# A change to a kernel

A Trainium2 kernel in Tile. Each change is traced through the code before it is run; then its result is given, and at the end why.

## The inputs

From the reference program:

~~~python
D_MODEL = 1024
BATCH = 1
SEQ = 1024
DEPTH = 2
HEAD_DIM = 64
GRID_W = 64
Q_BLOCK = 128
ROPE_THETA = 10000.0
EPS = 1e-6
FORGET_FLOOR = 1e-6
A_HEADS = 6
A_KV_HEADS = 2
B_HEADS = 6
B_QK_DIM = HEAD_DIM // 2
C_HEADS = 4
C_KEY_DIM = 64
C_VAL_DIM = 64
C_CHUNK = 64
A_WIDTH = A_HEADS * HEAD_DIM
B_WIDTH = B_HEADS * HEAD_DIM
C_WIDTH = C_HEADS * C_VAL_DIM
MIX_WIDTH = A_WIDTH + B_WIDTH + C_WIDTH
IN_SIZES = [A_HEADS * HEAD_DIM, A_KV_HEADS * HEAD_DIM, A_KV_HEADS * HEAD_DIM,
            B_HEADS * 2 * B_QK_DIM, B_HEADS * 2 * B_QK_DIM, B_HEADS * HEAD_DIM,
            C_HEADS * C_KEY_DIM, C_HEADS * C_KEY_DIM, C_HEADS * C_KEY_DIM,
            C_HEADS * C_VAL_DIM, C_HEADS * C_VAL_DIM]
IN_TOTAL = sum(IN_SIZES)
D_FF = 4 * D_MODEL
kernel_name = "hymba_style_bidir_hybrid_encoder"
_first_inputs = setup_inputs
_narrow_inputs = setup_inputs
~~~

The reference program's inputs, by name, type and shape:

~~~text
x: float32 [1, 1024, 1024]
c: float32 [1, 1024]
w_mod: float32 [2, 1024, 6144]
b_mod: float32 [2, 6144]
w_in: float32 [2, 1024, 3072]
a_qk_norm: float32 [2, 2, 64]
diff_lambda: float32 [2, 4, 32]
diff_subln: float32 [2, 64]
hgrn_lower_bounds: float32 [2, 256]
hgrn_norm: float32 [2, 64]
w_out: float32 [2, 1024, 1024]
w_ff1: float32 [2, 1024, 4096]
w_ff2: float32 [2, 4096, 1024]
final_norm: float32 [1024]
~~~

## The kernel

This version passes the check below. Parts that the changes do not touch are left out, as marked.

~~~python
import math
from contextlib import ExitStack
import numpy as np
import concourse.bass as bass
import concourse.tile as tile
from concourse import mybir
from concourse._compat import with_exitstack
F32 = mybir.dt.float32
F32R = mybir.dt.float32r
I32 = mybir.dt.int32
AF = mybir.ActivationFunctionType
ALU = mybir.AluOpType
AX = mybir.AxisListType
PSUM = bass.MemoryType.PSUM
DRAM = bass.MemoryType.DRAM
P = 128
D = 1024
S = 1024
KT = D // P
HALF = 512
NFF = 4 * D // P
DEPTH = 2
EPS = 1e-6
FORGET_FLOOR = 1e-6
TINY = 1e-37
CH = 128
NCH = S // CH
LEVELS = (128, 64, 32, 16)
MID = 8
QSCALE = 2.0 ** -24
CSEQ = "fofsffosffsf"
NIN = 3
MB = 3
WAT = 4
LH = 8
OPRE = (3, 4, 5)
DEFER = (True, False)
MODAUX = 0
MACT = ()
OPN = (((0, 3, 6), False, (1, 3, 5)), ((), False, ()))
TAILW = 256
LAG = 99
NEARLY = 2
FINPE = ()
ONPE = ()
LOPOOL = ((), ())
NIP = ()
ZB = 0
FORD = "xawn"
HP = {"C": 1000, "in": 1000, "post": 1000, "start": 3000}
ORDER = """b0 m lm v0 m B00 v1 bk1 m bq1 m bk2 B10 bq2 B20 lb m ff m fb m ci ak aq0 aq1
aq2 m cq0 cg0 cq1 cg1 C A00 A10 A20 A01 A11 A21 B01 B21 B11"""
RAWA = 1
BPOOL = ((1, 1, 1), (1, 1, 1))
MWB = 2
STB = 2
QSTB, KSTB, PB, PTB, T2B, WB, NB, RAWF, WFB = 4, 2, 3, 6, 6, 3, 3, 2, 4
NLEV = len(LEVELS)
SWAP16 = [(i + 16) % 32 for i in range(32)]
T_AQ, T_AK, T_BQ, T_BK, T_CQ, T_CG = 0, 3, 4, 7, 10, 12
G_V0, G_V1, G_FF, G_FB, G_CI = 0, 1, 2, 3, 4
def rope_tables():
    inv = np.float32(10000.0) ** (-np.arange(0, 32, 2, dtype=np.float32) / np.float32(32))
    t = np.arange(S)
    row = (t // 64).astype(np.float32)[:, None] * inv[None, :]
    col = (t % 64).astype(np.float32)[:, None] * inv[None, :]
    one = t.astype(np.float32)[:, None] * inv[None, :]
    out = np.zeros((4, P, S), np.float32)
    for p in range(P):
        sgn = np.float32(-1.0 if (p % 32) < 16 else 1.0)
        a = (row if (p % 64) < 32 else col)[:, p % 16]
        b = one[:, p % 16]
        out[0, p], out[1, p] = np.cos(a), sgn * np.sin(a)
        out[2, p], out[3, p] = np.cos(b), sgn * np.sin(b)
    return out
def halves(L):
    u = np.arange(CH)
    first = u % L < L // 2
    return u[first], u[~first]
def scan_tables():
    r = np.arange(CH)
    kcols, qcols = [], []
    m = np.zeros((2, CH, NLEV + 2, CH), np.float32)
    for i, L in enumerate(LEVELS):
        for u in range(CH):
            bd = (u // L) * L + L // 2
            if u >= bd:
                m[0, (r >= bd) & (r <= u), i, u] = 1
                m[1, (r >= bd) & (r < u), i, u] = 1
            else:
                m[0, (r > u) & (r < bd), i, u] = 1
                m[1, (r >= u) & (r < bd), i, u] = 1
    for u in range(CH):
        bd = (u // MID) * MID + MID // 2
        if u >= bd:
# ... lines 96 to 102 left out
    eye = np.eye(CH, dtype=np.float32)
    scm, sck = [], []
    for d in range(2):
        hv = [halves(L) for L in LEVELS]
        kc = [m[d, :, i, hv[i][d]].T for i in range(NLEV)]
        qc = [m[d, :, i, hv[i][1 - d]].T for i in range(NLEV)]
        scm.append(np.concatenate(kc + [-m[d, :, NLEV]] + qc + [m[d, :, NLEV], m[d, :, NLEV + 1]], 1))
        sck.append(np.concatenate([eye[:, hv[i][d]] for i in range(NLEV)] + [eye], 1))
    tri = np.stack([(r[:, None] > r[None, :]), (r[:, None] < r[None, :])]).astype(np.float32)
# ... lines 112 to 115 left out
    lev[:, NLEV + 1, :] = r[:, None] == r[None, :]
    return np.stack(scm), np.stack(sck), tri, lev
def const_arrays():
    ident = np.eye(P, dtype=np.float32)
# ... lines 120 to 125 left out
    return {
        "cst": np.ascontiguousarray(np.stack([ident, ones, bones])),
        "sel": sel,
        "rope": rope_tables(),
        "scm": m,
        "sct": tri,
        "sck": mk,
        "scl": lev,
    }
@with_exitstack
def tile_hybrid_encoder(ctx: ExitStack, tc: tile.TileContext, I, out, depth=DEPTH, dbg=None):
    nc = tc.nc
    dma = nc.sync.dma_start
    from contextlib import nullcontext
    def hp(k):
        return tc.high_priority(offset=HP[k]) if k in HP else nullcontext()
    nc.scalar.preload_act_table_set("natural_log_exp_and_others")
    dram = ctx.enter_context(tc.tile_pool(name="dram", bufs=1, space=DRAM))
    const = ctx.enter_context(tc.tile_pool(name="const", bufs=1, side="left"))
    psmm = ctx.enter_context(tc.tile_pool(name="psmm", bufs=2, space=PSUM))
    psS = ctx.enter_context(tc.tile_pool(name="psS", bufs=2, space=PSUM))
    psx = ctx.enter_context(tc.tile_pool(name="psx", bufs=2, space=PSUM))
    def mmt():
        return psmm.tile([P, HALF], F32, name="mm", tag="mm")
    def auxt():
        return psx.tile([P, HALF], F32, name="aux", tag="aux")
    def big():
        return psS.tile([P, S], F32, name="S", tag="S")
    cst = const.tile([P, 3, P], F32, name="cst")
    ident, ones, bones = cst[:, 0, :], cst[:, 1, :], cst[:, 2, :]
    sel = const.tile([8, 4, P], F32, name="sel")
    fing = const.tile([P, KT], F32, name="fing")
    modc = [const.tile([P, 48], F32, name=f"modc{l}") for l in range(depth)]
    def load_constants():
        dma(modc[0], I["b_mod"][0])
        dma(sel, I["sel"])
        dma(fing, I["fin"])
        for l in range(1, depth):
            dma(modc[l], I["b_mod"][l])
    def sigmoid_parts(pool, z, n, tag, bufs=None):
        a = pool.tile([P, n], F32, name="sg_a", tag=tag, bufs=bufs)
        nc.scalar.activation(a, z, AF.Abs)
        nc.scalar.activation(a, a, AF.Exp, scale=-1.0)
        nc.scalar.activation(a, a, AF.Ln, bias=1.0)
        nc.vector.scalar_tensor_tensor(a, z, 0.0, a, op0=ALU.min, op1=ALU.subtract)
        return a
    cond = const.tile([P, KT], F32, name="cond")
    cin = const.tile([P, KT], F32, name="cin")
# ... lines 174 to 178 left out
    def modulation(l, pool, pieces, on_act):
        for pc_ in pieces:
            acc = pool.tile([P, HALF], F32, name="macc", tag="macc", bufs=1)
            for kt in range(KT):
                w = pool.tile([P, HALF], F32, name="mw", tag="mw", bufs=MWB)
# ... lines 184 to 198 left out
    def modulation_sums():
        while mod_pending:
            l, pc_, acc = mod_pending.pop(0)
            with hp("mod"):
                ps = (mmt, auxt)[MODAUX]()
                for j in range(4):
                    nc.tensor.matmul(ps[:, j:j + 1], acc[:, j * P:(j + 1) * P], ones[:, 0:1], start=True, stop=True)
            m = modc[l][:, pc_ * 4:pc_ * 4 + 4]
            nc.vector.tensor_add(m, m, ps[:, 0:4])
            if pc_ // 2 in (1, 4):
                nc.vector.tensor_scalar_add(m, m, 1.0)
    mod_pending = []
    def modulation_start(l, pool, hook):
        cw = pool.tile([P, KT, 32], F32, name="cw", tag="cw", bufs=1)
# ... lines 213 to 215 left out
        for j in range(KT):
            w = pool.tile([P, KT, 2 * P], F32, name="mw8", tag="mw8", bufs=MB)
# ... lines 218 to 220 left out
            for kt in range(KT):
                q = 32 * (kt % 4)
                nc.tensor.matmul(ps[q:q + 32, 0:2 * P], cw[:, kt, :], w[:, kt, :], start=kt < 4, stop=kt >= 4)
            rows = pool.tile([P, 2 * P], F32, name="mrow", tag="mrow", bufs=2)
            nc.scalar.copy(rows, ps[:, 0:2 * P])
            pt = auxt()
            for i in range(2):
                nc.tensor.matmul(pt[:, i:i + 1], rows[:, i * P:(i + 1) * P], ones[:, 0:1], start=True, stop=True)
            m = m2[:, :, j:j + 1]
            nc.vector.tensor_add(m, m, pt[:, 0:2].unsqueeze(2))
# ... lines 231 to 233 left out
    def wunit(pool, src):
        if isinstance(pool, list):
            pool.append(pool.pop(0))
            pool = pool[-1]
        raw = pool.tile([P, D], F32, name="w_raw", tag="w_raw", bufs=raw_bufs[0])
        dma(raw, src)
        hi = pool.tile([P, D], F32R, name="w_hi", tag="w_hi")
        nc.scalar.copy(hi, raw)
        lo = pool.tile([P, D], F32R, name="w_lo", tag="w_lo")
        lo_eng[0].tensor_sub(lo, raw, hi.bitcast(F32))
        return hi, lo
    def mm3(ps, wh, wl, ah, al, first, last):
        nc.tensor.matmul(ps, wh, ah, start=first, stop=False)
        nc.tensor.matmul(ps, wh, al, start=False, stop=False)
        nc.tensor.matmul(ps, wl, ah, start=False, stop=last)
    def split(dst_hi, dst_lo, src, eng=None):
        nc.scalar.copy(dst_hi, src)
        (eng or nc.gpsimd).tensor_sub(dst_lo, src, dst_hi.bitcast(F32))
    def rstd_tile(ps, scale, m, y, t, eng, eps=EPS):
        nc.vector.tensor_scalar(m, ps, -0.5 * scale, -0.5 * eps, op0=ALU.mult, op1=ALU.add)
        nc.scalar.activation(y, m, AF.Ln, scale=-2.0)
        nc.scalar.activation(y, y, AF.Exp, scale=-0.5)
        nc.scalar.activation(t, y, AF.Square)
        eng.tensor_mul(t, t, m)
        nc.vector.scalar_tensor_tensor(y, t, 1.5, y, op0=ALU.add, op1=ALU.mult)
        return y
    def norm_tiles(pool):
        return (pool.tile([P, HALF], F32, name="n_acc", tag="n2"), pool.tile([P, HALF], F32, name="n_y", tag="n_y", bufs=1),
                pool.tile([P, HALF], F32, name="n_t2", tag="n2"))
    def norm_stats(pool, xh, pst, sqtag="n2", on_pe=False, cs=slice(0, HALF), tiles=None, pooladd=()):
        if tiles is None:
            acc = pool.tile([P, HALF], F32, name="n_acc", tag="n2")
# ... lines 266 to 268 left out
        for j in range(KT):
            sq = acc
            if j > 0:
                sq = pool.tile([P, HALF], F32, name="n_sq", tag=sqtag, bufs=2 if sqtag == "ffr" else None)[:, cs]
            nc.scalar.activation(sq, xh[j][:, cs], AF.Square)
            if on_pe:
                nc.tensor.matmul(ps, ones, sq, start=j == 0, stop=j == KT - 1)
            elif j > 0:
                (nc.gpsimd if j in pooladd else nc.vector).tensor_add(acc, acc, sq)
        if not on_pe:
            nc.tensor.matmul(ps, ones, acc, start=True, stop=True)
        if tiles is None:
            y = pool.tile([P, HALF], F32, name="n_y", tag="n_y", bufs=1)
            t = pool.tile([P, HALF], F32, name="n_t2", tag="n2")
        return rstd_tile(ps, 1.0 / D, acc, y[:, cs], t[:, cs], nc.vector)
    def norm_out(hpool):
        return [hpool.tile([P, KT, HALF], F32R, name=n, tag="h") for n in ("h_hi", "h_lo")]
    def norm_apply(pool, hpool, xh, y, l, which, inplace, onpool=(), cs=slice(0, HALF), dst=None):
        sh, sc = modc[l][:, 24 * which:24 * which + 8], modc[l][:, 24 * which + 8:24 * which + 16]
        hi, lo = dst or norm_out(hpool)
        for j in range(KT):
            x, h, o = xh[j][:, cs], hi[:, j, cs], lo[:, j, cs]
            t = x if inplace else pool.tile([P, HALF], F32, name="n_t", tag="n2")[:, cs]
# ... lines 292 to 300 left out
    def norm_mod(pool, hpool, xh, l, which, pst, inplace, onpool=(), on_pe=False, pooladd=()):
        return norm_apply(pool, hpool, xh, norm_stats(pool, xh, pst, on_pe=on_pe, pooladd=pooladd), l, which, inplace, onpool)
    def dt_(name, shape):
        return dram.tile(shape, F32, name=name)
# ... lines 305 to 307 left out
    for l in range(depth):
# ... lines 309 to 313 left out
        s.bk = [dt_(f"bk{l}_{j}", [2, P, S]) for j in range(3)]
        s.v = [dt_(f"v{l}_{j}", [P, NCH, 64]) for j in range(8)]
        s.cq = [dt_(f"cq{l}_{j}", [P, S]) for j in range(2)]
        s.cg = [dt_(f"cg{l}_{j}", [P, S]) for j in range(2)]
        s.lf = [dt_(f"lf{l}_{j}", [NCH, P, 2, 4, P]) for j in range(2)]
        s.cv = dt_(f"cv{l}", [NCH, P, 256])
        s.o = [dt_(f"o{l}_{j}", [2, P, S]) for j in range(KT)]
        scr.append(s)
    def proj_feat(h, wts):
        ps = mmt()
        hi, lo = h
        for kt in range(KT):
            wh, wl = wts[0][:, kt * P:(kt + 1) * P], wts[1][:, kt * P:(kt + 1) * P]
            mm3(ps, wh, wl, hi[:, kt, :], lo[:, kt, :], kt == 0, kt == KT - 1)
        return ps
    def proj_tok(hT, units, t0):
        ps = mmt()
        hi, lo = hT[t0 // 4]
        for tt in range(t0, t0 + 2):
            ts = slice((tt % 4) * P, (tt % 4 + 1) * P)
            o = ps[:, (tt - t0) * 256:(tt - t0 + 1) * 256]
            for kt in range(KT):
                uh, ul = units[kt // 4]
                ws = slice((kt % 4) * 256, (kt % 4 + 1) * 256)
                nc.tensor.matmul(o, hi[:, kt, ts], uh[:, ws], start=kt == 0, stop=False)
                nc.tensor.matmul(o, hi[:, kt, ts], ul[:, ws], start=False, stop=False)
                nc.tensor.matmul(o, lo[:, kt, ts], uh[:, ws], start=False, stop=kt == KT - 1)
        return ps
    def rope_store(tp, z, sh, cosT, sinT, hs, dst):
        nc.vector.stream_shuffle(sh, z, SWAP16)
        nc.gpsimd.tensor_mul(sh, sh, sinT[:, hs])
        nc.gpsimd.tensor_mul(z, z, cosT[:, hs])
        nc.gpsimd.tensor_add(z, z, sh)
        hi = tp.tile([P, HALF], F32R, name="r_hi", tag="thi", bufs=2)
        lo = tp.tile([P, HALF], F32R, name="r_lo", tag="tlo", bufs=2)
        split(hi, lo, z)
        dma(dst[0, :, hs], hi.bitcast(F32))
        dma(dst[1, :, hs], lo.bitcast(F32))
    def a_post(tp, pt, ps, gcol, cosT, sinT, half, dst):
        hs = slice(half * HALF, (half + 1) * HALF)
        z = tp.tile([P, HALF], F32, name="z", tag="t2")
        nc.scalar.copy(z, ps)
        sq = tp.tile([P, HALF], F32, name="zsq", tag="t2")
        nc.scalar.activation(sq, z, AF.Square)
        mp = mmt()
        nc.tensor.matmul(mp, bones, sq, start=True, stop=True)
        y = tp.tile([P, HALF], F32, name="zy", tag="t2")
        t = tp.tile([P, HALF], F32, name="zt", tag="t2")
# ... lines 362 to 364 left out
    def b_post(tp, zp, ps, scale, cosT, sinT, half, dst):
        hs = slice(half * HALF, (half + 1) * HALF)
        z = zp.tile([P, HALF], F32, name="z", tag="t2")
        nc.scalar.activation(z, ps, AF.Copy, scale=scale)
        t = tp.tile([P, HALF], F32, name="zt", tag="t2")
        rope_store(tp, z, t, cosT, sinT, hs, dst)
    def v_post(tp, ps, tt, heads, s):
        hd = tp.tile([P, 4, 2, 64], F32, name="v_st", tag="st", bufs=STB)
        nc.scalar.copy(hd.rearrange("p h t c -> p t h c"), ps.rearrange("p (t h c) -> p t h c", t=2, h=4))
        for k, h in enumerate(heads):
            dma(s.v[h][:, tt:tt + 2, :], hd[:, k])
    def sm_scores(qs, ks, sl):
        sp = big()
        for hh in range(2):
            for i, q in enumerate(qs):
                nc.tensor.matmul(sp[:, hh * HALF:(hh + 1) * HALF], q[:, sl], ks[:, hh * HALF:(hh + 1) * HALF],
                                 start=i == 0, stop=i == len(qs) - 1)
        return sp
    def sm_exp(ap, sp, nm, z):
        nc.vector.tensor_reduce(nm, sp, axis=AX.X, op=ALU.max, negate=True)
        p = ap["P"].tile([P, S], F32, name="pr", tag="pr")
        nc.scalar.activation(p, sp, AF.Exp, bias=nm, accum_out=z)
        return p
    def token_rows(ap, rr, func, scale, bank):
        nc.tensor.transpose(bank[0:8, 0:P], rr, ident)
        rt = ap["tp"].tile([8, P], F32, name="rt", tag="rt", bufs=1)
        nc.scalar.activation(rt, bank[0:8, 0:P], func, scale=scale)
        return rt
    def transpose_out(p, pt, qb, engines):
        for g in range(2):
            tp = auxt()
            for j in range(4):
                kt = g * 4 + j
                nc.tensor.transpose(tp[:, j * P:(j + 1) * P], p[:, kt * P:(kt + 1) * P], ident)
            engines[g](pt[g][:, :, qb * P:(qb + 1) * P], tp.rearrange("p (j q) -> p j q", j=4))
    def pv(vt, pts, o, hp):
        ps = auxt()
        for kt in range(KT):
            for c in range(2):
                nc.tensor.matmul(ps[64 * c:64 * c + 64, 0:256], vt[:, kt, :], pts[c][kt // 4][:, kt % 4, :],
                                 start=kt == 0, stop=kt == KT - 1)
        nc.scalar.copy(o[64 * hp:64 * hp + 64, 0:256], ps[0:64, 0:256])
        nc.vector.tensor_copy(o[64 * hp:64 * hp + 64, 256:512], ps[64:128, 0:256])
    def load_v(ap, s, h):
        vt = ap["V"].tile([P, KT, 64], F32, name="vt", tag="vt")
        dma(vt, s.v[h])
        return vt
    def o_store(tp, o, cs, l, row, hq):
        n = 256
        hi = tp.tile([P, n], F32R, name="o_hi", tag="ahi", bufs=1)
        lo = tp.tile([P, n], F32R, name="o_lo", tag="alo", bufs=1)
        split(hi, lo, o[:, cs])
        ds = slice(hq * HALF + cs.start, hq * HALF + cs.stop)
        dma(scr[l].o[row][0, :, ds], hi.bitcast(F32))
        dma(scr[l].o[row][1, :, ds], lo.bitcast(F32))
    def pt_tiles(ap):
        return [ap["PT"].tile([P, 4, 256], F32, name="pt", tag="pt", bufs=PTB) for _ in range(2)]
    def attention_a(ap, l, heads, hq):
        s = scr[l]
        hs = slice(hq * HALF, (hq + 1) * HALF)
        for h in heads:
            g = h // 3
            if ap.get("ag") != (g, hq):
                ap["ag"] = (g, hq)
                ks = ap["kst"].tile([P, S], F32R, name="ks", tag="kst")
# ... lines 430 to 433 left out
            if h % 2 == 0:
                ap["o"] = ap["O"].tile([P, HALF], F32, name="o", tag="o")
                ap["rr"] = ap["sm"].tile([P, 8], F32, name="rr", tag="rr", bufs=2)
# ... lines 437 to 439 left out
            for i in range(2):
                q = ap["qst"].tile([P, HALF], F32R, name="qs", tag="qst")
# ... lines 442 to 445 left out
            for qp in range(2):
                pts.append(pt_tiles(ap))
                for qb in range(2):
                    b = 2 * qp + qb
                    c = (h % 2) * 4 + b
                    col = ap["sm"].tile([P, 4], F32, name="col", tag="col")
# ... lines 452 to 457 left out
            if h % 2 == 1:
# ... lines 459 to 461 left out
                for b in range(4):
                    nc.tensor.matmul(rp[:, b * P:(b + 1) * P], sel[:, b, :], rt, start=True, stop=True)
                nc.vector.tensor_mul(o, o, rp)
                for q in range(2):
                    o_store(ap["tp"], o, slice(q * 256, q * 256 + 256), l, h // 2, hq)
    def attention_b(ap, l, lamc, subg, heads, hq):
        s = scr[l]
        hs = slice(hq * HALF, (hq + 1) * HALF)
        for h in heads:
            if h % 2 == 0:
                ap["o"] = ap["O"].tile([P, HALF], F32, name="o", tag="o")
                ap["rr"] = ap["sm"].tile([P, 8], F32, name="rr", tag="rr", bufs=2)
# ... lines 474 to 476 left out
            for c in range(2):
                r0 = ((2 * h + c) % 4) * 32
                ks = ap["kst"].tile([P, S], F32R, name="ks", tag="kst")
                qs = ap["qst"].tile([P, HALF], F32R, name="qs", tag="qst")
# ... lines 481 to 487 left out
            for qp in range(2):
                pts.append(pt_tiles(ap))
                for qb in range(2):
# ... lines 491 to 493 left out
                    col = ap["sm"].tile([P, 4], F32, name="col", tag="col")
# ... lines 495 to 501 left out
                    nc.vector.scalar_tensor_tensor(r2, z1, lamc, r2, op0=ALU.mult, op1=ALU.mult)
                    if b < BPOOL[hq][h // 2]:
                        nc.scalar.activation(p2, p2, AF.Copy, scale=r2)
                        nc.gpsimd.tensor_add(p1, p1, p2)
                    else:
                        nc.vector.scalar_tensor_tensor(p1, p2, r2, p1, op0=ALU.mult, op1=ALU.add)
                    with hp('ts'):
                        transpose_out(p1, pts[qp], qb, (nc.scalar.copy, nc.scalar.copy))
            with hp('pv'):
                pv(vt, pts, o, h % 2)
            if h % 2 == 1:
                tp = ap["tp"]
                rt = token_rows(ap, rr, AF.Square, math.sqrt(64 * EPS), auxt())
                for q in range(2):
                    cs = slice(q * 256, q * 256 + 256)
                    sq, y, t = [tp.tile([P, 256], F32, name="oq", tag="at1", bufs=3) for _ in range(3)]
                    nc.scalar.activation(sq, o[:, cs], AF.Square)
                    mp = auxt()
                    for i in range(2):
                        bs = slice(i * P, (i + 1) * P)
                        nc.tensor.matmul(mp[:, bs], sel[:, 2 * q + i, :], rt, start=True, stop=False)
                        nc.tensor.matmul(mp[:, bs], bones, sq[:, bs], start=False, stop=True)
                    rstd_tile(mp[:, 0:256], 1.0 / 64, sq, y, t, nc.gpsimd, 0.0)
                    nc.vector.scalar_tensor_tensor(o[:, cs], o[:, cs], subg, y, op0=ALU.mult, op1=ALU.mult)
                    o_store(tp, o, cs, l, 3 + h // 2, hq)
    def silu_store(tp, ps, half, dst, scale):
        hs = slice(half * HALF, (half + 1) * HALF)
        z = tp.tile([P, HALF], F32, name="z", tag="t2")
        nc.scalar.copy(z, ps)
        a = sigmoid_parts(tp, z, HALF, "t2")
        nc.scalar.activation(a, a, AF.Exp)
        nc.vector.scalar_tensor_tensor(z, z, scale, a, op0=ALU.mult, op1=ALU.mult)
        dma(dst[:, hs], z)
    def gates_store(tp, ps, tt, d, s, lb, lolb):
        n = HALF
        z = tp.tile([P, n], F32, name="z", tag="t2")
        nc.scalar.copy(z, ps)
        a = sigmoid_parts(tp, z, n, "t2")
        def two(t):
            return t.rearrange("p (t c) -> p t c", t=2)
        def bc(t):
            return t.unsqueeze(1).to_broadcast([P, 2, 256])
        nc.vector.tensor_add(two(a), two(a), bc(lolb))
        nc.vector.tensor_sub(z, a, z)
        nc.scalar.activation(a, a, AF.Exp)
        nc.vector.tensor_add(two(a), two(a), bc(lb))
        nc.vector.tensor_scalar_max(a, a, FORGET_FLOOR)
        nc.scalar.activation(a, a, AF.Ln)
        for i, t in enumerate((a, z)):
            st = tp.tile([P, 2, 2, 2, P], F32R, name="g_st", tag="st", bufs=STB)
            src = t.rearrange("p (t r c) -> p t r c", t=2, r=2)
            split(st[:, :, :, 0, :], st[:, :, :, 1, :], src)
            for pr in range(2):
                dma(s.lf[pr][tt:tt + 2, :, d, 2 * i:2 * i + 2, :].rearrange("t p k c -> p t k c"),
                    st.bitcast(F32)[:, :, pr, :, :])
    def scan_c(cf, cp, l, hgain, fronts_done):
        s = scr[l]
        NC = I["scm"].shape[2]
        NK = I["sck"].shape[2]
        LB = 64 * NLEV
        def rounded(name, src, n):
            t = cf.tile([P, 2, n], F32R, name=name, tag=name, bufs=1)
            for d in range(2):
                ld = cf.tile([P, n], F32, name="c_ld", tag="lf2")
                dma(ld, src[d])
                nc.vector.tensor_copy(t[:, d, :], ld)
            return t
        scm = rounded("scm", I["scm"], NC)
        sck = rounded("sck", I["sck"], NK)
        sct = rounded("sct", I["sct"], P)
        idr = sck[:, 0, NK - P:]
        onr = cf.tile([P, 2], F32R, name="onr", tag="onr", bufs=1)
        nc.vector.tensor_copy(onr, ones[:, 0:2])
        scl = cp.tile([P, NLEV + 2, P], I32, name="scl", tag="scl", bufs=1)
        dma(scl, I["scl"])
        st = cp.tile([P, 2, 2, NCH, P], F32, name="st", tag="st", bufs=1)
        nc.gpsimd.memset(st.rearrange("p a b c e -> p (a b c e)"), 0.0)
        dg = cp.tile([P, 2, 2, P], F32, name="dg", tag="dg", bufs=1)
        nc.gpsimd.memset(dg.rearrange("p a b t -> p (a b t)"), 0.0)
        for i in range(NCH - 1):
            ch = (i, NCH - 1 - i)
            lf = cf.tile([P, 2, 2, 4, P], F32R, name="lf1", tag="lf2")
            vv = cp.tile([P, 2, 2, P], F32, name="vv1", tag="vp2")
            for d in range(2):
                for pr in range(2):
                    dma(lf.bitcast(F32)[:, d, pr, :, :], s.lf[pr][ch[d], :, d, :, :])
                dma(vv[:, d, :, :], s.cv[ch[d]].rearrange("p (a b) -> p a b", a=2))
            es = mmt()
            tot = mmt()
            for d in range(2):
                o = es[:, d * 256:(d + 1) * 256]
                for k in range(4):
                    nc.tensor.matmul(o, sct[:, d, :] if k < 2 else idr, lf[:, d, :, k, :], start=k == 0, stop=k == 3)
            for d in range(2):
                for pr in range(2):
                    for hl in range(2):
                        nc.tensor.matmul(tot[:, (2 * d + pr) * 2:(2 * d + pr) * 2 + 2], lf[:, d, pr, hl, :], onr,
                                         start=hl == 0, stop=hl == 1)
            ex = cf.tile([P, 2, 2, P], F32, name="ex1", tag="ex1", bufs=2)
            nc.scalar.activation(ex.rearrange("p a b c -> p (a b c)"), es, AF.Exp)
            lam = cf.tile([P, 8], F32, name="lam1", tag="lam1")
            nc.scalar.activation(lam, tot[:, 0:8], AF.Exp)
            up = mmt()
            for d in range(2):
                for pr in range(2):
                    nc.tensor.matmul(up[:, (2 * d + pr) * P:(2 * d + pr + 1) * P], ex[:, d, pr, :], vv[:, d, pr, :],
                                     start=True, stop=True)
            for d in range(2):
                nx = ch[d] + 1 if d == 0 else ch[d] - 1
                for pr in range(2):
                    for b in range(2):
                        bs = slice(64 * b, 64 * b + 64)
                        u = up[bs, (2 * d + pr) * P + 64 * b:(2 * d + pr) * P + 64 * b + 64]
                        nc.vector.scalar_tensor_tensor(
                            st[bs, d, pr, nx, bs], st[bs, d, pr, ch[d], bs], lam[bs, (2 * d + pr) * 2:(2 * d + pr) * 2 + 1],
                            u, op0=ALU.mult, op1=ALU.add)
        NT = 2 * CH
        eng = nc.gpsimd
        def front(pr, c0, res):
            tsl = slice(c0 * CH, c0 * CH + NT)
            lf = cf.tile([P, 2, 2, 4, P], F32R, name="lf2", tag="lf2")
            dma(lf.bitcast(F32).rearrange("p c d h n -> p c (d h n)"),
                s.lf[pr][c0:c0 + 2].rearrange("c p d h n -> p c (d h n)"))
            vp = cp.tile([P, 2, 2, P], F32, name="vp2", tag="vp2")
            nc.gpsimd.memset(vp[:, :, 0, 64:128], 0.0)
            nc.gpsimd.memset(vp[:, :, 1, 0:64], 0.0)
            for h in range(2):
                dma(vp[:, :, h, 64 * h:64 * h + 64],
                    s.cv[c0:c0 + 2, :, pr * P + 64 * h:pr * P + 64 * h + 64].rearrange("c p e -> p c e"))
            qt = cf.tile([P, NT], F32, name="q2", tag="q2")
            dma(qt, s.cq[pr][:, tsl])
            gt = cp.tile([P, NT], F32, name="g2", tag="g2")
            dma(gt, s.cg[pr][:, tsl])
            K = cp.tile([P, NLEV, NT], F32, name="K", tag="K")
            Q = cp.tile([P, NLEV, 2, 2, 64], F32, name="Q", tag="Q")
            Km = cp.tile([P, 2, NT], F32, name="Km", tag="Km")
            Qm = cp.tile([P, 2, 2, NT], F32, name="Qm", tag="Qm")
            for d in range(2):
                for c in range(2):
                    cs = slice(c * CH, (c + 1) * CH)
                    ek = mmt()
                    for k in range(4):
                        m = scm[:, d, 0:NK] if k < 2 else sck[:, d, :]
                        nc.tensor.matmul(ek[:, 0:NK], lf[:, c, d, k, :], m, start=k == 0, stop=k == 3)
                    for i in range(NLEV):
                        hf = LEVELS[i] // 2
                        nc.scalar.activation(K[:, i, cs].rearrange("p (b x l) -> p x b l", x=2, l=hf)[:, d],
                                             ek[:, i * 64:(i + 1) * 64].rearrange("p (b l) -> p b l", l=hf), AF.Exp)
                    nc.scalar.activation(Km[:, d, cs], ek[:, LB:NK], AF.Exp)
                    if c == 1:
                        yield
                    eq = mmt()
                    for k in range(2):
                        nc.tensor.matmul(eq, lf[:, c, d, k, :], scm[:, d, NK:NC], start=k == 0, stop=k == 1)
                    nc.scalar.activation(Q[:, :, 1 - d, c, :], eq[:, 0:LB].rearrange("p (i u) -> p i u", i=NLEV), AF.Exp)
                    nc.scalar.activation(Qm[:, d, :, cs], eq[:, LB:].rearrange("p (k u) -> p k u", k=2), AF.Exp)
                    if c == 0 or d == 1:
                        yield
            for d in range(2):
                eng.tensor_mul(Qm[:, d], Qm[:, d], qt.unsqueeze(1).to_broadcast([P, 2, NT]))
            for i in range(NLEV):
                q = Q[:, i].rearrange("p x c u -> p x (c u)").rearrange("p x (b l) -> p x b l", l=LEVELS[i] // 2)
                eng.tensor_mul(q, q, qt.rearrange("p (b x l) -> p x b l", x=2, l=LEVELS[i] // 2))
            res += [pr, c0, tsl, vp, gt, K, Q, Km, Qm]
            yield
        def scores(res):
            pr, c0, tsl, vp, gt, K, Q, Km, Qm = res
            A = cp.tile([P, 2, 2, P], F32, name="A", tag="A")
            def score(pairs):
                sp = [mmt(), mmt()]
                for i, (k, q) in enumerate(pairs):
                    for c in range(2):
                        for h in range(2):
                            hs = slice(64 * h, 64 * h + 64)
                            o = (2 * i + c) * P
                            nc.tensor.matmul(sp[h][:, o:o + P], k(hs, c), q(hs, c), start=True, stop=True)
                return [t.rearrange("p (i c t) -> p i c t", i=2, c=2) for t in sp]
            def natural(t, i):
                hf = LEVELS[i] // 2
                return lambda hs, c: t[hs, i, :, c, :].rearrange("p x (b l) -> p b x l", l=hf)
            def mid(t):
                return lambda hs, c: t[hs, c * CH:(c + 1) * CH]
            def bc(i):
                return scl[:, i, :].unsqueeze(1).to_broadcast([P, 2, P])
            sp = score([(mid(Km[:, d, :]), mid(Qm[:, d, 0, :])) for d in range(2)])
            for h in range(2):
                nc.scalar.copy(A[:, h], sp[h][:, 0])
                nc.vector.copy_predicated(A[:, h], bc(NLEV), sp[h][:, 1])
                nc.vector.copy_predicated(dg[:, h], bc(NLEV + 1), sp[h][:, 1])
            yield
            for i in range(0, NLEV, 2):
                sp = score([(mid(K[:, j, :]), natural(Q, j)) for j in (i, i + 1)])
                for j in range(2):
                    for h in range(2):
                        nc.vector.copy_predicated(A[:, h], bc(i + j), sp[h][:, j])
                if i == 0:
                    yield
            eng.tensor_add(A, A, dg)
            res.append(A)
            yield
        def output(res):
            pr, c0, tsl, vp, gt, K, Q, Km, Qm, A = res
            op = mmt()
            for c in range(2):
                cs = slice(c * CH, (c + 1) * CH)
                for h in range(2):
                    nc.tensor.matmul(op[:, cs], vp[:, c, h, :], A[:, h, c, :], start=h == 0, stop=False)
                for d in range(2):
                    nc.tensor.matmul(op[:, cs], st[:, d, pr, c0 + c, :], Qm[:, d, 1, cs], start=False, stop=d == 1)
            o = cp.tile([P, NT], F32, name="o2", tag="o2")
            nc.scalar.activation(o, op[:, 0:NT], AF.Copy, scale=1.0 / QSCALE)
            yield
            sq = cp.tile([P, NT], F32, name="sq2", tag="t1", bufs=4)
            nc.scalar.activation(sq, o, AF.Square)
            mp = mmt()
            nc.tensor.matmul(mp[:, 0:NT], bones, sq, start=True, stop=True)
            y = cp.tile([P, NT], F32, name="y2", tag="t1", bufs=4)
            t = cp.tile([P, NT], F32, name="t2c", tag="t1", bufs=4)
            rstd_tile(mp[:, 0:NT], 1.0 / 64, sq, y, t, eng)
            nc.vector.scalar_tensor_tensor(o, o, hgain, y, op0=ALU.mult, op1=ALU.mult)
            eng.tensor_mul(o, o, gt)
            hi = cp.tile([P, NT], F32R, name="o_hi", tag="ohi", bufs=1)
            lo = cp.tile([P, NT], F32R, name="o_lo", tag="olo", bufs=1)
            split(hi, lo, o)
            dma(s.o[6 + pr][0, :, tsl], hi.bitcast(F32))
            dma(s.o[6 + pr][1, :, tsl], lo.bitcast(F32))
            yield
        units = [(pr, 2 * q4) for q4 in range(NCH // 2) for pr in range(2)]
        res = {}
        run = {}
        for n in range(len(units) + 2):
            if n < len(units):
                res[n] = []
                run["f"] = front(*units[n], res[n])
            if 0 <= n - 1 < len(units):
                run["s"] = scores(res[n - 1])
            if 0 <= n - 2 < len(units):
                run["o"] = output(res[n - 2])
            for k in CSEQ:
                if k in run:
                    next(run[k], None)
            if n == len(units) - 1:
                fronts_done()
    SIDES = ("left", "right")
    def open_pools(specs):
        c = ExitStack()
        return c, {n: c.enter_context(tc.tile_pool(name=nm, bufs=b, side=sd)) for n, nm, b, sd in specs}
    def load_x(pool, l, half, tag="x"):
        xh = []
        for j in range(KT):
            x = pool.tile([P, HALF], F32, name="x", tag=tag)
            dma(x, I["xT"][j * P:(j + 1) * P, half * HALF:(half + 1) * HALF] if l == 0 else scr[l].x[j][half])
            xh.append(x)
        return xh
    def input_pools(l, side):
        return open_pools([("tp", f"t_in{l}", T2B, side), ("w", f"w_in{l}", WB, side)])
    hctx, h_ = open_pools([("h", "h0", 4, "left")])
    raw_bufs[0] = RAWA
    first_in = input_pools(0, "left")
    c0, q0 = open_pools([("x", "x_in", 2 * KT, "right"), ("n", "n_in", NIN, "right"), ("m", "m_in", 1, "right")])
    ready = []
    def hook(j):
        if j == WAT:
            ready.extend(wunit(first_in[1]["w"], I["w_feat"][0, t]) for t in (T_BK, T_BQ))
    with hp("start"):
        dma(cst, I["cst"].rearrange("i p n -> p i n"))
        xin = [load_x(q0["x"], 0, half) for half in range(2)]
        for xh in xin:
            y = norm_stats(q0["n"], xh, mmt, on_pe=True)
            for x in xh:
                nc.vector.tensor_mul(x, x, y)
        load_constants()
        nc.vector.tensor_scalar_add(modc[0][:, 8:16], modc[0][:, 8:16], 1.0)
        hT = [norm_out(h_["h"]) for _ in range(2)]
        for j in modulation_start(0, q0["m"], hook):
            b, c = modc[0][:, j:j + 1], modc[0][:, 8 + j:9 + j]
            for half in range(2):
                t, h, o = xin[half][j], hT[half][0][:, j, :], hT[half][1][:, j, :]
                nc.scalar.activation(h, t, AF.Identity, scale=c, bias=b)
                nc.vector.tensor_scalar(t, t, c, b, op0=ALU.mult, op1=ALU.add)
                (nc.vector if half else nc.gpsimd).tensor_sub(o, t, h.bitcast(F32))
    c0.close()
    for l in range(depth):
        s = scr[l]
        A, B = SIDES[l % 2], SIDES[1 - l % 2]
        last = l == depth - 1
        lam_init = 0.8 - 0.6 * math.exp(-0.3 * l)
        wctx, w_ = first_in if l == 0 else input_pools(l, A)
        actx, ap = open_pools([(n, f"at{l}_{n}", b, B) for n, b in (
            ("tp", 1), ("kst", KSTB), ("qst", QSTB), ("V", 2), ("P", PB), ("PT", 3), ("O", 2), ("sm", 4))])
        wp, tp = w_["w"], w_["tp"]
        raw_bufs[0] = RAWA
        lo_eng[0] = nc.vector
        pp = const
        pc = pp.tile([P, 4], F32, name=f"pc{l}")
        dma(pc, I["gains"][l])
        nc.vector.tensor_scalar_mul(pc[:, 0:1], pc[:, 0:1], 0.125)
        nc.vector.tensor_scalar_mul(pc[:, 2:3], pc[:, 2:3], 1.0 - lam_init)
        lam2 = pp.tile([P, 3], F32, name=f"lam2_{l}")
        lb = tp.tile([P, 256], F32, name="lb", tag="lb", bufs=1)
        lolb = tp.tile([P, 256], F32, name="lolb", tag="lolb", bufs=1)
        def lambda_column():
            lp = tp.tile([P, 4, 32], F32, name="lp", tag="t2")
            dma(lp.rearrange("p a b -> p (a b)"), I["lam"][l].partition_broadcast(P))
            pr_ = tp.tile([P, 2, 32], F32, name="pr_", tag="t2")
            for i in range(2):
                nc.vector.tensor_mul(pr_[:, i, :], lp[:, 2 * i, :], lp[:, 2 * i + 1, :])
            nc.vector.reduce_sum(lam2[:, 0:2], pr_, axis=AX.X)
            nc.scalar.activation(lam2[:, 0:2], lam2[:, 0:2], AF.Exp)
            nc.vector.tensor_sub(lam2[:, 2:3], lam2[:, 0:1], lam2[:, 1:2])
            nc.vector.tensor_scalar(lam2[:, 2:3], lam2[:, 2:3], lam_init, -1.0, op0=ALU.add, op1=ALU.mult)
        def lower_bounds():
            lbt = tp.tile([P, DEPTH, 256], F32, name="lbt", tag="t2")
# ... lines 815 to 832 left out
        def feat_tiles(jobs):
            with hp('in'):
                feat_tiles_(jobs)
        def tok_group(g, post):
            with hp('in'):
                tok_group_(g, post)
        def feat_tiles_(jobs):
            ws = [ready.pop(0) if ready else wunit(wp, I["w_feat"][l, j[0]]) for j in jobs]
            for half in range(2):
                for w, j in zip(ws, jobs):
                    ps = proj_feat(hT[half], w)
                    with hp('post'):
                        j[1](ps, half)
        def tok_group_(g, post):
            units = [wunit(wp, I["w_tok"][l, g, i]) for i in range(2)]
            for tt in range(0, NCH, 2):
                ps = proj_tok(hT, units, tt)
                with hp('post'):
                    post(ps, tt)
        def tables(i):
            c = tp.tile([P, S], F32, name="cosT", tag="tab", bufs=2)
            dma(c, I["rope"][i])
            sn = tp.tile([P, S], F32, name="sinT", tag="tab", bufs=2)
            dma(sn, I["rope"][i + 1])
            return c, sn
        def ci_post(ps, tt):
            z = tp.tile([P, HALF], F32, name="z", tag="t2")
            nc.scalar.copy(z, ps)
            dma(s.cv[tt:tt + 2].rearrange("t p c -> p t c"), z.rearrange("p (t c) -> p t c", t=2))
# ... lines 862 to 865 left out
        def mod_some(n):
            modulation_sums()
            modulation(0, tp, mp[0][:n], bool(mp[0]) and mp[0][0] in MACT)
            mp[0] = mp[0][n:]
        tab = {}
        def table(i):
            if i not in tab:
                tab[i] = tables(i)
            return tab[i]
        def rope_b(k, dst, sc):
            t = table(2)
            return (k, lambda ps, half: b_post(tp, tp, ps, sc, t[0], t[1], half, dst))
        def rope_a(k, dst, g):
            t = table(0)
            return (k, lambda ps, half: a_post(tp, ap["PT"], ps, pc[:, g:g + 1], t[0], t[1], half, dst))
# ... lines 881 to 900 left out
        def attend(tok):
            k, pr, hq = tok[0], int(tok[1]), int(tok[2])
            with hp("att"):
                if k == "A":
                    attention_a(ap, l, (2 * pr, 2 * pr + 1), hq)
                else:
                    ap["ag"] = None
                    attention_b(ap, l, lamc, subg, (2 * pr, 2 * pr + 1), hq)
        def load_o(half, pool, rows, oT=None):
            if oT is None:
                oT = [pool.tile([P, KT, HALF], F32R, name="oT", tag="h") for _ in range(2)]
            for j in rows:
                for i in range(2):
                    dma(oT[i].bitcast(F32)[:, j, :], s.o[j][i, :, half * HALF:(half + 1) * HALF])
            return oT
        for tok in ORDER.split():
            if tok == "C":
                modulation_sums()
# ... lines 919 to 924 left out
                def early_weights():
                    cctx.close()
                    raw_bufs[0] = 1
                    lo_eng[0] = nc.gpsimd
                    wctx, w_ = open_pools([("w", f"w0_{l}", WFB // 2, A)])
                    return wctx, w_["w"], [wunit(w_["w"], I["w_out"][l, j]) for j in range(NEARLY)]
# ... lines 931 to 943 left out
        g1, g2 = modc[l][:, 16:24], modc[l][:, 40:48]
        G = 2
        NG = NFF // G
        def out_proj(half, xpool, hpool, oT, rows):
            hs = slice(half * HALF, (half + 1) * HALF)
            first = units0 if half == 0 else [wunit(wp, I["w_out"][l, 0])]
            oT = load_o(half, hpool, rows, oT)
            xh = load_x(xpool, l, half)
            for j in range(KT):
                ps = proj_feat(oT, first[j] if j < len(first) else wunit(wp, I["w_out"][l, j]))
                nc.vector.scalar_tensor_tensor(xh[j], ps, g1[:, j:j + 1], xh[j], op0=ALU.mult, op1=ALU.add)
            if dbg is not None and l == 0:
                for j in range(KT):
                    dma(dbg["x1"][j * P:(j + 1) * P, hs], xh[j])
            return xh, norm_mod(npool, hpool, xh, l, 1, (mmt, auxt)[half], False, *OPN[half])
        def w1_units(g):
            return [wunit(wp, I["w_ff1"][l, g * G + i]) for i in range(G)]
        def w2_units(g):
            return [wunit(wp, I["w_ff2"][l, (g * G + i) * P:(g * G + i + 1) * P, :]) for i in range(G)]
        def ff1(h, w1):
            outs = []
            for i in range(G):
                ps = proj_feat(h, w1[i])
                a = act.tile([P, 2, HALF], F32R, name="act", tag="act")
                r = npool.tile([P, HALF], F32, name="ff_r", tag="ffr", bufs=2)
                nc.scalar.activation(r, ps, AF.Relu)
                nc.scalar.activation(a[:, 0, :], r, AF.Square)
                nc.vector.tensor_mul(r, r, r)
                nc.gpsimd.tensor_sub(a[:, 1, :], r, a[:, 0, :].bitcast(F32))
                outs.append(a)
            return outs
        def ff2(xh, w2, acts, wide, c0=0, n=HALF):
            cs = slice(c0, c0 + n)
            for j in range(KT):
                if not wide:
# ... lines 979 to 994 left out
        def ffn_half(xh, h, groups, wide, finish=None):
# ... lines 996 to 999 left out
            for k, g in enumerate(groups):
                nxt = ff1(h, w1_units(groups[k + 1])) if k + 1 < len(groups) else None
                w2 = w2_units(g)
                if finish is None or nxt is not None:
                    ff2(xh, w2, prev, wide)
                else:
                    for c0 in range(0, HALF, TAILW):
                        ff2(xh, w2, prev, wide, c0, TAILW)
                        finish(slice(c0, c0 + TAILW))
                prev = nxt
        def ffn_both(xa, ha, xb, hb, groups, hook):
# ... lines 1011 to 1033 left out
        def tail(half, xh, cs=slice(0, HALF), tiles=None):
# ... lines 1035 to 1042 left out
            if not last:
                dst = nxt[half] if half < len(nxt) else None
                r = norm_apply(npool, h_["h"], xh, y, l + 1, 0, half not in NIP, LOPOOL[half], cs, dst)
                if dst is None:
# ... lines 1047 to 1056 left out
        def hook(g):
            modulation_sums()
            if l + 1 < depth and 0 <= g - LH < 6:
                modulation(l + 1, mpool, (2 * (g - LH), 2 * (g - LH) + 1), False)
# ... lines 1061 to 1075 left out
def lay_out(inputs):
    a = {k: np.asarray(v) for k, v in inputs.items()}
    def feat(w):
        k, n = w.shape
        return w.reshape(k // P, P, n // P, P).transpose(2, 1, 0, 3).reshape(n // P, P, k)
    def tok(w):
        return w.reshape(2, 4, P, 256).transpose(0, 2, 1, 3).reshape(2, P, 1024)
# ... lines 1083 to 1101 left out
    o["gains"] = np.stack([np.stack([np.tile(qk[l, 0], 2), np.tile(qk[l, 1], 2), np.tile(a["diff_subln"][l], 2),
                                     np.tile(a["hgrn_norm"][l], 2)], 1) for l in range(DEPTH)])
# ... lines 1104 to 1108 left out
def kernel(**inputs):
# ... lines 1110 to 1114 left out
    for name, arr in data.items():
        aps[name] = nc.dram_tensor(f"in_{name}", arr.shape, mybir.dt.from_np(arr.dtype), kind="ExternalInput").ap()
    out = nc.dram_tensor("out_0_dram", (D, S), F32, kind="ExternalOutput").ap()
# ... lines 1118 to 1123 left out
~~~

## The check

Each version is built for the chip and then run in the instruction-level simulator with its race detector on. The run must end, and the outputs must be finite and agree with the reference within bounds. A version can fail by a data race, a semaphore race, a deadlock, NaN or inf, wrong values, a read of memory that it has not written, or a refusal by the build. The simulator fills memory that was never written with NaN and refuses most reads of bytes that still belong to an earlier tile. Tile gives a tile its slot at its first write; tiles of one tag take their slots in the order in which the code first writes them, while other ready work may be reordered; a deadlock over slots is found when the kernel is built.

## Change 1, to the kernel above

~~~diff
--- before.py
+++ after.py
@@ -29,6 +29,8 @@
 MID = 8
 QSCALE = 2.0 ** -24
 CSEQ = "fofsffosffsf"
+SSEQ = "s s f0 s f0 f0 s f0 f0 f0 f1 s f1 f1 c0 s f1 f1 c0 s f1 f1 c0"
+LFB = 4
 NIN = 3
 MB = 3
 WAT = 4
@@ -562,7 +564,7 @@
         def rounded(name, src, n):
             t = cf.tile([P, 2, n], F32R, name=name, tag=name, bufs=1)
             for d in range(2):
-                ld = cf.tile([P, n], F32, name="c_ld", tag="lf2")
+                ld = cf.tile([P, n], F32, name="c_ld", tag="lf2", bufs=LFB)
                 dma(ld, src[d])
                 nc.vector.tensor_copy(t[:, d, :], ld)
             return t
@@ -578,24 +580,24 @@
         nc.gpsimd.memset(st.rearrange("p a b c e -> p (a b c e)"), 0.0)
         dg = cp.tile([P, 2, 2, P], F32, name="dg", tag="dg", bufs=1)
         nc.gpsimd.memset(dg.rearrange("p a b t -> p (a b t)"), 0.0)
-        for i in range(NCH - 1):
+        def state(i):
             ch = (i, NCH - 1 - i)
-            lf = cf.tile([P, 2, 2, 4, P], F32R, name="lf1", tag="lf2")
-            vv = cp.tile([P, 2, 2, P], F32, name="vv1", tag="vp2")
+            lf = [cf.tile([P, 2, 4, P], F32R, name="lf1", tag="lf2", bufs=LFB) for _ in range(2)]
+            vv = cp.tile([P, 2, 2, P], F32, name="vv1", tag="vv1")
             for d in range(2):
                 for pr in range(2):
-                    dma(lf.bitcast(F32)[:, d, pr, :, :], s.lf[pr][ch[d], :, d, :, :])
+                    dma(lf[d].bitcast(F32)[:, pr, :, :], s.lf[pr][ch[d], :, d, :, :])
                 dma(vv[:, d, :, :], s.cv[ch[d]].rearrange("p (a b) -> p a b", a=2))
             es = mmt()
             tot = mmt()
             for d in range(2):
                 o = es[:, d * 256:(d + 1) * 256]
                 for k in range(4):
-                    nc.tensor.matmul(o, sct[:, d, :] if k < 2 else idr, lf[:, d, :, k, :], start=k == 0, stop=k == 3)
+                    nc.tensor.matmul(o, sct[:, d, :] if k < 2 else idr, lf[d][:, :, k, :], start=k == 0, stop=k == 3)
             for d in range(2):
                 for pr in range(2):
                     for hl in range(2):
-                        nc.tensor.matmul(tot[:, (2 * d + pr) * 2:(2 * d + pr) * 2 + 2], lf[:, d, pr, hl, :], onr,
+                        nc.tensor.matmul(tot[:, (2 * d + pr) * 2:(2 * d + pr) * 2 + 2], lf[d][:, pr, hl, :], onr,
                                          start=hl == 0, stop=hl == 1)
             ex = cf.tile([P, 2, 2, P], F32, name="ex1", tag="ex1", bufs=2)
             nc.scalar.activation(ex.rearrange("p a b c -> p (a b c)"), es, AF.Exp)
@@ -619,9 +621,10 @@
         eng = nc.gpsimd
         def front(pr, c0, res):
             tsl = slice(c0 * CH, c0 * CH + NT)
-            lf = cf.tile([P, 2, 2, 4, P], F32R, name="lf2", tag="lf2")
-            dma(lf.bitcast(F32).rearrange("p c d h n -> p c (d h n)"),
-                s.lf[pr][c0:c0 + 2].rearrange("c p d h n -> p c (d h n)"))
+            lf = [cf.tile([P, 2, 4, P], F32R, name="lf2", tag="lf2", bufs=LFB) for _ in range(2)]
+            for d in range(2):
+                dma(lf[d].bitcast(F32).rearrange("p c h n -> p c (h n)"),
+                    s.lf[pr][c0:c0 + 2, :, d].rearrange("c p h n -> p c (h n)"))
             vp = cp.tile([P, 2, 2, P], F32, name="vp2", tag="vp2")
             nc.gpsimd.memset(vp[:, :, 0, 64:128], 0.0)
             nc.gpsimd.memset(vp[:, :, 1, 0:64], 0.0)
@@ -642,7 +645,7 @@
                     ek = mmt()
                     for k in range(4):
                         m = scm[:, d, 0:NK] if k < 2 else sck[:, d, :]
-                        nc.tensor.matmul(ek[:, 0:NK], lf[:, c, d, k, :], m, start=k == 0, stop=k == 3)
+                        nc.tensor.matmul(ek[:, 0:NK], lf[d][:, c, k, :], m, start=k == 0, stop=k == 3)
                     for i in range(NLEV):
                         hf = LEVELS[i] // 2
                         nc.scalar.activation(K[:, i, cs].rearrange("p (b x l) -> p x b l", x=2, l=hf)[:, d],
@@ -652,7 +655,7 @@
                         yield
                     eq = mmt()
                     for k in range(2):
-                        nc.tensor.matmul(eq, lf[:, c, d, k, :], scm[:, d, NK:NC], start=k == 0, stop=k == 1)
+                        nc.tensor.matmul(eq, lf[d][:, c, k, :], scm[:, d, NK:NC], start=k == 0, stop=k == 1)
                     nc.scalar.activation(Q[:, :, 1 - d, c, :], eq[:, 0:LB].rearrange("p (i u) -> p i u", i=NLEV), AF.Exp)
                     nc.scalar.activation(Qm[:, d, :, cs], eq[:, LB:].rearrange("p (k u) -> p k u", k=2), AF.Exp)
                     if c == 0 or d == 1:
@@ -727,14 +730,22 @@
             dma(s.o[6 + pr][1, :, tsl], lo.bitcast(F32))
             yield
         units = [(pr, 2 * q4) for q4 in range(NCH // 2) for pr in range(2)]
-        res = {}
+        res = {n: [] for n in range(len(units))}
+        fronts = [front(*units[n], res[n]) for n in range(len(units))]
+        both = [scores(res[n]) for n in range(len(units))]
         run = {}
+        step = 0
+        for k in SSEQ.split():
+            if k == "s":
+                state(step)
+                step += 1
+            else:
+                next((fronts if k[0] == "f" else both)[int(k[1])], None)
         for n in range(len(units) + 2):
             if n < len(units):
-                res[n] = []
-                run["f"] = front(*units[n], res[n])
+                run["f"] = fronts[n]
             if 0 <= n - 1 < len(units):
-                run["s"] = scores(res[n - 1])
+                run["s"] = both[n - 1]
             if 0 <= n - 2 < len(units):
                 run["o"] = output(res[n - 2])
             for k in CSEQ:
~~~

### Trace

1. Hunks in order.
 - Constants: `SSEQ` (a step order) and `LFB = 4`.
 - `rounded`: `c_ld` in tag `lf2` now has `bufs=LFB`.
 - The state loop becomes `def state(i)`; `lf` becomes two tiles `[P, 2, 4, P]` in `lf2`; `vv` moves from tag `vp2` to a new tag `vv1`.
 - State matmuls index `lf[d][:, :, k, :]` and `lf[d][:, pr, hl, :]`.
 - `front`: two `lf` tiles, one load per `d`; matmuls index `lf[d][:, c, k, :]`.
 - Driver: all fronts and scores are made up front, `SSEQ` runs the states among `f0`, `f1`, `c0`, then the `CSEQ` loop runs as before. PSUM tag `mm` (2 slots) is used in a new order.

2. Shapes in `state`. `lf[d].bitcast(F32)[:, pr, :, :]` is [128, 4, 128]; the source `s.lf[pr][ch[d], :, d, :, :]` from `[NCH, P, 2, 4, P]` is [128, 4, 128]. Both `pr` are loaded, so each tile is fully written before any matmul. The moving operand `lf[d][:, :, k, :]` is [128, 2, 128], 256 columns, into `es[:, d*256:(d+1)*256]`. The stationary `lf[d][:, pr, hl, :]` is [128, 128], as before. The values are those of the old `lf[:, d, pr, ...]`.

3. Shapes in `front`. The source `s.lf[pr][c0:c0 + 2, :, d]` has dims c=2, p=128, h=4, n=128, and becomes [128, 2, 512]; the destination `"p c h n -> p c (h n)"` is [128, 2, 512]. Dim 0 on the SBUF side is the partitions, and later dims step within the row. The tile is F32R viewed as F32, so the DMA does not cast. `lf[d][:, c, k, :]` equals the old `lf[:, c, d, k, :]`.

4. Does `SSEQ` run seven states? The `s` tokens: two at the start, one after the first `f0`, one after `f0 f0`, one after `f1`, then two after `c0`: 7 = `NCH - 1`, with `step` 0 to 6. For d=0 the last writes chunk 7, for d=1 chunk 0 (`ch[1]` = 1, `nx` = 0). All chunks of `st` are therefore written, or zeroed by the memset, before the first `output`, which is only stepped in the later loop.

5. Is `res[0]` filled before the first `c0`? Yields of `front`: (d0,c0) one after eq; (d0,c1) one after ek and none after eq; (d1,c0) one; (d1,c1) two; one final after `res +=`. Six in all. `f0` occurs 1+2+3 = 6 times, so the sixth executes `res +=`, and `c0` follows. `scores(res[n])` unpacks only at its first `next`, since it is a generator. `f1` occurs 1+2+2+2 = 7 times: six finish it and the seventh returns the default `None`. `c0` occurs three times; `scores` yields after the mid part, after i=0, and after `res.append(A)`. A0 is appended.

6. The later loop. n=0: front 0 is exhausted, so `next(..., None)` does nothing. n=1: front 1 and scores 0 are exhausted. n=2: `CSEQ` gives front 2 seven steps, scores 1 three, output 0 two. `res[1]` has its nine entries by then; `output(res[0])` sees ten. At n=7 front 7 ends before `fronts_done()`; scores and outputs at n=8 and 9 use no `cf` tile by the printed code. No unit is skipped.

7. Slots of `lf2`: can four slots lock? The six `c_ld` tiles drain through `tensor_copy`, each before the next program need. State 0 takes two and state 1 two; front 0 takes two once state 0 or 1 releases; state 2 takes two. Front 0's `lf[1]` is still needed when state 3 arrives, after three `f0` steps: its (d1,c1) matmuls come in steps 4 and 5. Question: does state 3 need front 0's slots? Live then are front 0's pair (at most) and state 2's, and all of state 2's readers were emitted earlier.

8. If slots rotated strictly, state 3's second tile would wait on front 0's `lf[1]`, while `es` and `tot` held both `mm` slots that front 0's next `ek` needs: a cycle. Tile, however, allocates from a pool of free slots, a slot being returned when all accessors of its tile are done. State 2's two slots become free from earlier work alone, so state 3 takes those. States 4, 5 and 6 sit beside front 1's pair only, because front 0's last matmuls precede `f1`. Front 2 comes after front 1's end. At most four are needed at each first write, so this closes.

9. Slots of `mm`. `state` uses `es`, `tot`, then `up`; `es` and `tot` are evacuated by the `AF.Exp` calls into `ex` and `lam` before `up` is needed for a slot. In `front`, `ek` and `eq` are evacuated into K, Km, Q, Qm. `score` takes two tiles, evacuated by copy or `copy_predicated`. A `yield` never leaves an `mm` tile with readers still unemitted: each yield in `front` follows the activations, and each in `scores` follows the reads. Interleaving at these points is thus safe for two slots.

10. Slots of the `cp` tags. Front 1's K, Q, Km, Qm, vp are written while front 0's remain for scores 0 and output 0; front 2's are written before output 0 reads vp and Qm. The old loop had the same demand: at n=1 `f` came before `s`, and at n=2 `f` before `o`. States no longer take `vp2` slots, which only lowers the load there. `vv1` is read by `up` in its own `state`, so its slots drain in order.

11. PSUM flags. `es` has two groups on disjoint columns of one bank. The d=0 group finishes before the d=1 group's `start`, which clears only bits. `tot` likewise runs pair by pair. `up` uses single matmuls. None changed in order within a tile. Dependencies over SBUF, PSUM and the DRAM scratch are Tile's, including `dg` between scores 0 and scores 1.

12. Space. `lf2` is 4 slots of max(896*4 = 3584, 4096) = 4096 B, 16 KiB; before, a slot was 8 KiB times the pool's `bufs`, which is in left-out lines. `vv1` adds 2 KiB per `cp` buffer. The pool specs at `C` are partly left out, so no total can be formed; the growth is a few KiB against the 208 KiB or so usable that the Trainium skill gives.

13. Weighing. No wrong index, unfilled `res` entry or unordered access was found. The riskiest new access is state 3's load of `lf2` while front 0 still holds `lf[1]`; it is closed by state 2's tiles being released by `nc.tensor.matmul(o, ... lf[d][:, :, k, :] ...)` and the `tot` matmuls emitted before it. Residual risks are a slot deadlock and the unseen space total. The forecast is a pass.

Verdict before the run: it passes the check (chance of passing: 77 in 100).

### Result

The version passed the check. It also gave the right result on a Trainium2 chip.

## Why change 1 passed

A near version deadlocked:

~~~text
DeadlockException: Deadlock detected!
Tile g2_5010 (needed by I-5011, InstDMACopy from kernel.py::637) is waiting for a slot of tag 'g2' (without tag= or offset=, a tile's tag is its name) of pool 'cb0' (bufs=2); all of that tag's slots are held by g2_4578, g2_4749.
Tile vv1_4772 (needed by I-4775, InstDMACopy from kernel.py::590) is waiting for a slot of tag 'vp2' of pool 'cb0' (bufs=2); all of that tag's slots are held by vp2_4571, vp2_4742.
Tile lf1_4935 (needed by I-4940, InstDMACopy from kernel.py::589) is waiting for a slot of tag 'lf2' of pool 'ca0' (bufs=5); all of that tag's slots are held by lf1_4861, lf1_4862, lf1_4934, lf2_4738, lf2_4739.
[cut]
~~~

From that version to this one:

~~~diff
--- before.py
+++ after.py
@@ -31,5 +31,5 @@
 CSEQ = "fofsffosffsf"
 SSEQ = "s s f0 s f0 f0 s f0 f0 f0 f1 s f1 f1 c0 s f1 f1 c0 s f1 f1 c0"
-LFB = 5
+LFB = 4
 NIN = 3
 MB = 3
@@ -584,5 +584,5 @@
             ch = (i, NCH - 1 - i)
             lf = [cf.tile([P, 2, 4, P], F32R, name="lf1", tag="lf2", bufs=LFB) for _ in range(2)]
-            vv = cp.tile([P, 2, 2, P], F32, name="vv1", tag="vp2")
+            vv = cp.tile([P, 2, 2, P], F32, name="vv1", tag="vv1")
             for d in range(2):
                 for pr in range(2):
~~~

The place most exposed is the slot of `vv` in `state`. `SSEQ` starts `f1` before the fifth `s`, so states 4, 5 and 6 are written after fronts 0 and 1 have taken `vp2`. Those tiles are read in `output`, which runs only in the later loop, and `output(res[0])` also reads `st`, which the states finish.

In the near version `vv` shared `vp2`. The message gives that tag two slots, held by `vp2_4571` and `vp2_4742`, with `vv1_4772` waiting. By the code's order that is state 4. Its `up` cannot run without `vv`, so `st` is never finished, output 0 cannot free `vp2`, and the cycle closes. `g2_5010` is likely front 2, waiting on `g2` tiles that only output frees.

`tag="vv1"` cuts this: its users are states alone, and each tile's last reader, `up`, is in the same state. The rule comes from the message and the code: a tag's slots must not all be held by tiles whose last reader depends on the waiting tile.

The `lf2` line is likely downstream: five slots were full there, while four pass. No run of `LFB = 5` with `vv1`, or of `LFB = 4` with `vp2`, is shown. The old loop finished every state before any front, which protected the shared tag.

The trace in hindsight. The forecast was right. Step 10 decided it: states no longer take `vp2`, and `vv1` is read by `up` in its own `state`. It treated the retagging as only a lighter load and did not see that sharing would deadlock in this order; the last step instead named state 3's `lf2` load as riskiest. Recounted: seven `s`, six `f0`, seven `f1`, three `c0`; six yields in `front`, three in `scores`; four `lf2` slots of 4096 B. The pass settles the doubts left over slots and space. Step 12 rested on left-out pool specs; `cb0` has 2 buffers in the message, so `vv1` costs 4 KiB there.

To carry over. When a loop that ran to its end is interleaved with later stages, check each tag the two share: if the later stage's tiles are freed only by work that needs the loop's results, and they can hold all of that tag's slots before the loop's last step, give the loop's tile a tag of its own or the shared tag more slots.
